# A change to a kernel

A Trainium2 kernel in Tile. Each change is traced through the code before it is run; then its result is given, and at the end why.

## The inputs

From the reference program:

~~~python
D_MODEL = 1024
BATCH = 1
SEQ = 512
DEPTH = 2
CHUNK = 64
N_MIXERS = 2
N_SB_LAYERS = (DEPTH + 1) // 2
N_RG_LAYERS = DEPTH // 2
SB_HEADS = 16
SB_HEAD_DIM = D_MODEL // SB_HEADS
Q_BLOCK = 128
RG_WIDTH = D_MODEL
RG_BLOCKS = 16
RG_BLOCK_DIM = RG_WIDTH // RG_BLOCKS
RG_CONV = 4
RG_C = 8.0
D_FF = 4 * D_MODEL
EPS = 1e-6
kernel_name = 'hybrid_stickbreak_rglru_encoder'
_drawn_inputs = setup_inputs
def setup_inputs(seed: int = 0) -> dict:
    key = jax.random.key(seed)
    ks = jax.random.split(key, 20)
    f32 = jnp.float32
    res_scale = (2.0 * DEPTH) ** -0.5
    x = jax.random.normal(ks[0], (BATCH, SEQ, D_MODEL), f32)
    norm_mix = 1.0 + 0.02 * jax.random.normal(ks[1], (DEPTH, D_MODEL), f32)
    norm_mlp = 1.0 + 0.02 * jax.random.normal(ks[2], (DEPTH, D_MODEL), f32)
    mlp_w1 = jax.random.normal(ks[3], (DEPTH, D_MODEL, D_FF), f32) * D_MODEL ** -0.5
    mlp_w2 = jax.random.normal(ks[4], (DEPTH, D_FF, D_MODEL), f32) * (D_FF ** -0.5 * res_scale)
    sb_w_qkv = jax.random.normal(ks[5], (N_SB_LAYERS, D_MODEL, 3 * D_MODEL), f32) * D_MODEL ** -0.5
    sb_w_o = jax.random.normal(ks[6], (N_SB_LAYERS, D_MODEL, D_MODEL), f32) * (D_MODEL ** -0.5 * res_scale)
    rg_w_in = jax.random.normal(ks[7], (N_RG_LAYERS, D_MODEL, 2 * RG_WIDTH), f32) * D_MODEL ** -0.5
    rg_conv_w = jax.random.normal(ks[8], (N_RG_LAYERS, RG_CONV, RG_WIDTH), f32) * RG_CONV ** -0.5
    rg_conv_b = 0.01 * jax.random.normal(ks[9], (N_RG_LAYERS, RG_WIDTH), f32)
    rg_w_a = jax.random.normal(ks[10], (N_RG_LAYERS, RG_BLOCKS, RG_BLOCK_DIM, RG_BLOCK_DIM), f32) * RG_BLOCK_DIM ** -0.5
    rg_b_a = 0.01 * jax.random.normal(ks[11], (N_RG_LAYERS, RG_WIDTH), f32)
    rg_w_x = jax.random.normal(ks[12], (N_RG_LAYERS, RG_BLOCKS, RG_BLOCK_DIM, RG_BLOCK_DIM), f32) * RG_BLOCK_DIM ** -0.5
    rg_b_x = 0.01 * jax.random.normal(ks[13], (N_RG_LAYERS, RG_WIDTH), f32)
    u = jax.random.uniform(ks[14], (N_RG_LAYERS, RG_WIDTH), f32, 0.9, 0.999)
    s = u ** (1.0 / RG_C)
    rg_lambda = jnp.log(s) - jnp.log1p(-s)
    rg_w_o = jax.random.normal(ks[15], (N_RG_LAYERS, RG_WIDTH, D_MODEL), f32) * (RG_WIDTH ** -0.5 * res_scale)
    norm_final = 1.0 + 0.02 * jax.random.normal(ks[16], (D_MODEL,), f32)
    return {'x': x, 'norm_mix': norm_mix, 'norm_mlp': norm_mlp, 'mlp_w1': mlp_w1, 'mlp_w2': mlp_w2,
            'sb_w_qkv': sb_w_qkv, 'sb_w_o': sb_w_o, 'rg_w_in': rg_w_in, 'rg_conv_w': rg_conv_w,
            'rg_conv_b': rg_conv_b, 'rg_w_a': rg_w_a, 'rg_b_a': rg_b_a, 'rg_w_x': rg_w_x,
            'rg_b_x': rg_b_x, 'rg_lambda': rg_lambda, 'rg_w_o': rg_w_o, 'norm_final': norm_final}
def setup_inputs(seed=0):
    import zlib
    import numpy as np
    out = dict(_drawn_inputs(seed))
    spreads = {}
    factors = {'norm_mix': 4.687,
     'norm_mlp': 3.514,
     'rg_conv_b': 13.136,
     'rg_b_a': 64.0,
     'rg_b_x': 51.19,
     'norm_final': 8.1}
    for name, (base, spread) in spreads.items():
        noise = np.random.default_rng([zlib.crc32(name.encode()), seed]).standard_normal(out[name].shape)
        drawn = base * np.exp(spread * noise) if base else spread * noise
        out[name] = __import__('jax').numpy.asarray(drawn.astype(out[name].dtype))
    for name, factor in factors.items():
        out[name] = (out[name] * factor).astype(out[name].dtype)
    return out
~~~

## The kernel

This version passes the check below. Parts that the changes do not touch are left out, as marked.

~~~python
from contextlib import ExitStack, nullcontext
from itertools import chain, count, islice
import numpy as np
import concourse.bass as bass
import concourse.tile as tile
from concourse import mybir
from concourse.masks import make_identity
from concourse._compat import with_exitstack
F32 = mybir.dt.float32
F32R = mybir.dt.float32r
AF = mybir.ActivationFunctionType
ALU = mybir.AluOpType
PSUM = bass.MemoryType.PSUM
P = 128
S = 512
D = 1024
C = D // P
DFF = 4096
H = 16
HD = 64
EPS = 1e-6
# ... lines 22 to 37 stand in the diff
    ctx: ExitStack,
    tc: tile.TileContext,
    xT: bass.AP,
    cols: bass.AP,
    w_qk: bass.AP,
    w_v: bass.AP,
    w_so: bass.AP,
    w_in: bass.AP,
    w_gate: bass.AP,
    w_ro: bass.AP,
    w_m1: bass.AP,
    w_m2: bass.AP,
    w_last: bass.AP,
    g_final: bass.AP,
    out: bass.AP,
):
    nc = tc.nc
    V, A, G, PE = nc.vector, nc.scalar, nc.gpsimd, nc.tensor
    const = ctx.enter_context(tc.tile_pool(name="const", bufs=1))
    wpool = ctx.enter_context(tc.tile_pool(name="wpool", bufs=4))
    work = ctx.enter_context(tc.tile_pool(name="work", bufs=2))
    psum = ctx.enter_context(tc.tile_pool(name="psum", bufs=2, space=PSUM))
    TAGS = ("acc", "acc", "t", "t", "o", "o")
    turn = [0]
    def bank(tag=None):
        if tag is None:
            tag = TAGS[turn[0] % len(TAGS)]
            turn[0] += 1
        return psum.tile([P, S], F32, tag=tag, name=f"ps_{tag}")
    def f(ap):
        return ap.bitcast(F32)
    colt = const.tile([P, cols.shape[1]], F32, tag="colt", name="colt")
    def col(name):
        o, n = COLS[name]
        return colt[:, o : o + n]
    ones = const.tile([P, P], F32, tag="ones", name="ones")
    V.memset(ones, 1.0)
    ident = const.tile([P, P], F32, tag="ident", name="ident")
    make_identity(nc, ident)
    eps_t = const.tile([P, 1], F32, tag="eps", name="eps_t")
    V.memset(eps_t, EPS)
    A.activation(work.tile([P, 1], F32, tag="rt", name="early"), eps_t, AF.Sqrt)
    xgh = const.tile([P, C, S], F32R, tag="xgh", name="xgh")
    xgl = const.tile([P, C, S], F32R, tag="xgl", name="xgl")
    bh = const.tile([P, C, S], F32R, tag="bh", name="bh")
    bl = const.tile([P, C, S], F32R, tag="bl", name="bl")
    def halves(gname, c, xc):
        g = col(gname)[:, c : c + 1]
        A.activation(xgh[:, c, :], xc, AF.Identity, scale=g)
        V.scalar_tensor_tensor(xgl[:, c, :], xc, g, f(xgh[:, c, :]), ALU.mult, ALU.subtract)
    def inv_rms(ps):
        r = work.tile([P, S], F32, tag="r", name="r")
        A.activation(r, ps, AF.Sqrt, bias=eps_t, scale=1.0 / D)
        V.reciprocal(r, r)
        return r
    class Squares:
        def __init__(self):
            self.acc = work.tile([P, S], F32, tag="ssq", name="ssq", bufs=1)
        def chunk(self, c, xc):
            if c == 0:
                A.activation(self.acc, xc, AF.Square)
            else:
                sq = work.tile([P, S], F32, tag="sq", name="sq")
                A.activation(sq, xc, AF.Square)
                G.tensor_tensor(self.acc, self.acc, sq, ALU.add)
        def inv_rms(self):
            ps = bank("z")
            PE.matmul(ps, ones, self.acc, start=True, stop=True)
            return inv_rms(ps)
    def slab_parts(src, cuts):
# ... lines 108 to 116 stand in the diff
            V.tensor_tensor(wl[:, k, :], raw[:, k, :], f(wh[:, k, :]), ALU.subtract)
        return wh, wl, fetch, part
    wpools = [wpool]
    slabs = count()
    def slab(src, cut=1, ks=range(C)):
        raw = wpool.tile([P, C, P], F32, tag="raw", name="raw", bufs=3)
        k = slice(ks.start, ks.stop)
        nc.sync.dma_start(out=raw[:, k, :], in_=src[:, k, :])
        pool = wpools[next(slabs) % len(wpools)]
        wh = pool.tile([P, C, P], F32R, tag="wh", name="wh")
        wl = pool.tile([P, C, P], F32R, tag="wl", name="wl")
        for i in range(cut):
            k = slice(ks.start + i * len(ks) // cut, ks.start + (i + 1) * len(ks) // cut)
            A.copy(wh[:, k, :], raw[:, k, :])
            V.tensor_tensor(wl[:, k, :], raw[:, k, :], f(wh[:, k, :]), ALU.subtract)
        return wh, wl
    def three(ps, ah, al, wh, wl, start, stop):
        PE.matmul(ps, wh, ah, start=start, stop=False)
        PE.matmul(ps, wl, ah, start=False, stop=False)
        PE.matmul(ps, wh, al, start=False, stop=stop)
    def dense(src, ah, al, tag=None, halves=None, ks=range(C)):
        wh, wl = halves or slab(src, ks=ks)
        ps = bank(tag)
        for k in ks:
            three(ps, ah[:, k, :], al[:, k, :], wh[:, k, :], wl[:, k, :], k == ks[0], k == ks[-1])
        return ps
    NB = S // P
# ... lines 144 to 149 stand in the diff
        actx.enter_context(tc.manual_schedule(engines={mybir.EngineType.PE}))
        later = sp.tile([P, S], F32, tag="later", name="later")
        G.memset(later, 0.0)
        G.affine_select(
            later[:, S - P :], later[:, S - P :], pattern=[[-1, P]], compare_op=ALU.is_gt,
            fill=1.0, base=0, channel_multiplier=1,
        )
        scans = []
        for i in range(3):
            sc = sp.tile([P, S + 1], F32, tag=f"scan{i}", name=f"scan{i}")
            G.memset(sc[:, S : S + 1], 1.0)
            scans.append(sc)
        lasts = []
        for i in range(2):
            both = []
            for nm in ("h", "l"):
                t = sp.tile([P, 2 * P], F32R, tag=f"last{nm}{i}", name=f"last{nm}{i}")
                G.memset(f(t[:, :P]), 0.0)
                both.append(t)
# ... lines 169 to 180 stand in the diff
            xh = hp.tile([P, S], F32R, tag=f"{tag}h", name=f"{tag}h", bufs=1)
            xl = hp.tile([P, S], F32R, tag=f"{tag}l", name=f"{tag}l", bufs=1)
            A.copy(xh, x)
            V.tensor_tensor(xl, x, f(xh), ALU.subtract)
# ... lines 185 to 201 stand in the diff
                    then(pair, ps)
                yield
# ... lines 204 to 270 stand in the diff
                for k in range(C):
                    wh, wl = (u[:, k % 4, :] for u in ws[k // 4])
                    PE.matmul(ps, xgh[:, k, ts], wh, start=k == 0, stop=False)
                    PE.matmul(ps, xgh[:, k, ts], wl, start=False, stop=False)
                    PE.matmul(ps, xgl[:, k, ts], wh, start=False, stop=k == C - 1)
                    if k == C - 1:
                        vt = hp.tile([P, 4, P], F32R, tag=f"v{t}", name=f"v{t}")
                        pv = ps.rearrange("p (h d) -> p h d", h=4)
                        rc = norm["rc"][:, t : t + 1]
                        A.activation(vt[:, :, :HD], pv, AF.Identity, scale=rc)
                        V.scalar_tensor_tensor(
                            vt[:, :, HD:], pv, rc, f(vt[:, :, :HD]), ALU.mult, ALU.subtract
                        )
                        v[m, t] = vt
                    if k % 2:
                        yield
        def so_part(c):
            wh, wl = slab(w_so[c], ks=range(EARLY))
            ps = bank("acc")
            for k in range(EARLY):
                three(ps, bh[:, k, :], bl[:, k, :], wh[:, k, :], wl[:, k, :], k == 0, k == EARLY - 1)
                if k == EARLY - 1:
                    early[c] = work.tile([P, S], F32, tag="early", name="early")
                    A.copy(early[c], ps)
                yield
        def so_steps(c, tag):
            wh, wl = slab(w_so[c], CUT)
            ps = bank(tag)
            so[c] = ps, wh, wl
            for k in range(C - 2):
                three(ps, bh[:, k, :], bl[:, k, :], wh[:, k, :], wl[:, k, :], k == 0, False)
                yield
        def so_more(c, k):
# ... lines 304 to 309 stand in the diff
                for qb in range(NB):
                    n = (qb + 1) * P
                    nn = max(n, 2 * P)
                    lhsT = q[pair][j][:, qb * P : n]
# ... lines 314 to 323 stand in the diff
                        fill=0.0, base=0, channel_multiplier=1,
                    )
                    sc = scans[turns[0] % 3]
                    turns[0] += 1
                    V.tensor_tensor_scan(
                        sc[:, S - n : S][:, ::-1], keep[:, :n][:, ::-1], later[:, S - n :][:, ::-1],
                        1.0, ALU.mult, ALU.max,
                    )
                    G.tensor_tensor(wt, wt, sc[:, S - n + 1 : S + 1], ALU.mult)
# ... lines 333 to 339 stand in the diff
                tr = bank("t")
                for qb in range(kb, NB):
                    PE.transpose(
                        tr[:, (qb - kb) * P : (qb - kb + 1) * P],
                        w[pair, j, qb][:, kb * P : (kb + 1) * P], ident,
                    )
                if kb < NB - 1:
                    th = hp.tile([P, S], F32R, tag="th", name="th", bufs=3)
                    tl = hp.tile([P, S], F32R, tag="tl", name="tl", bufs=3)
                    dh, dl, q0 = th[:, :n], tl[:, :n], kb * P
                    ready[j, kb] = dh, dl, q0
                else:
                    mh, ml = lasts[j]
                    dh, dl, q0 = mh[:, P:], ml[:, P:], (kb - 1) * P
                    ready[j, kb] = mh, ml, q0
                A.copy(dh, tr[:, :n])
                V.tensor_tensor(dl, tr[:, :n], f(dh), ALU.subtract)
            def times(j, kb):
                if kb == 0:
                    po[j] = bank("o")
                mh, ml, q0 = ready[j, kb]
                vt = v[pair // 2, kb][:, pair % 2 * 2 + j, :]
                PE.matmul(po[j][:, q0:], vt, mh, start=kb == 0, stop=False)
                PE.matmul(po[j][:, q0:], vt, ml, start=False, stop=kb == NB - 1)
                if kb == NB - 1:
                    tmp = hp.tile([HD, S], F32, tag="otmp", name="otmp", bufs=1)
                    A.copy(tmp, po[j][HD:, :])
                    V.tensor_tensor(o[half[j], :], po[j][:HD, :], tmp, ALU.add)
            order = [(j, kb) for j in range(2) for kb in range(NB)]
            for i, g in enumerate(order):
                turn(*g)
                yield
                if i > 1:
                    times(*order[i - 2])
                    yield
            for g in order[-2:]:
                times(*g)
                yield
            A.copy(bh[:, pair, :], o)
            G.tensor_tensor(bl[:, pair, :], o, f(bh[:, pair, :]), ALU.subtract)
# ... lines 380 to 385 stand in the diff
                values = v_steps(p // 2)
            fill += qk(p)
            if p == 1:
                fill += [(v_steps(0), 2 * C)]
            else:
                fill += [(islice(values, C), C)]
        fill += [(so_part(c), EARLY) for c in (4, 5)]
# ... lines 393 to 406 stand in the diff
            (start + i * span / n, x, i)
            for x, (gen, n, start, span) in enumerate(chains) for i in range(n)
# ... lines 409 to 416 stand in the diff
                done += 1
        for _, x, _ in due[done:]:
# ... lines 419 to 452 stand in the diff
            ps = dense(w_m1[layer, q4 * C + c], xgh, xgl)
            if r is None:
                r = sq.inv_rms()
            t = mp.tile([P, S], F32, tag="t", name="t", bufs=3)
            V.scalar_tensor_tensor(t, ps, 0.0, r, ALU.max, ALU.mult)
            A.activation(bh[:, c, :], t, AF.Square)
            u = mp.tile([P, S], F32, tag="u", name="u")
            G.tensor_tensor(u, t, t, ALU.mult)
            G.tensor_tensor(bl[:, c, :], u, f(bh[:, c, :]), ALU.subtract)
        return r
    wctx = ExitStack()
    wpools[:] = [wpool, wpool, wctx.enter_context(tc.tile_pool(name="wmore", bufs=2))]
    with tc.tile_pool(name="mlp0", bufs=2) as mp:
        r = None
        for q4 in range(NQ):
            r = up(mp, 0, q4, r, sq)
            if q4 < NQ - 1:
                for c in range(C):
                    add_x(c, dense(w_m2[0, q4 * C + c], bh, bl))
            else:
                sq = residual(w_m2[0, q4 * C : (q4 + 1) * C], "mix1")
    with ExitStack() as rctx:
        rp1 = rctx.enter_context(tc.tile_pool(name="rp1", bufs=1))
        rp2 = rctx.enter_context(tc.tile_pool(name="rp2", bufs=2))
        rctx.enter_context(tc.manual_schedule(engines={mybir.EngineType.PE}))
        lam = col("lam")
# ... lines 479 to 483 left out
        V.tensor_scalar(ab, lam, -1.0, None, ALU.mult)
        V.tensor_tensor(ab, ab, lam, ALU.max)
        A.activation(pp, ab, AF.Sigmoid, scale=-1.0)
        V.tensor_scalar(den, pp, -1.0, 2.0, ALU.mult, ALU.add)
        V.reciprocal(den, den)
        V.tensor_tensor(s1, pp, den, ALU.mult)
        V.tensor_tensor(s2, s1, s1, ALU.mult)
        V.tensor_scalar(pl, s2, 1.0 / 17, 1.0 / 15, ALU.mult, ALU.add)
        for n in (13, 11, 9, 7, 5, 3, 1):
            V.tensor_tensor(pl, pl, s2, ALU.mult)
            V.tensor_scalar(pl, pl, 1.0 / n, None, ALU.add)
        V.tensor_tensor(pl, pl, s1, ALU.mult)
        V.tensor_scalar(den, lam, -1.0, 0.0, ALU.mult, ALU.max)
        V.scalar_tensor_tensor(c8, pl, 2.0, den, ALU.mult, ALU.add)
        V.tensor_scalar(c4, c8, RG_C * 0.5, None, ALU.mult)
        V.tensor_scalar(c8, c8, -RG_C, None, ALU.mult)
        graws = []
        for i in range(2):
            t = rp1.tile([P, 2, P], F32, tag=f"graw{i}", name=f"graw{i}")
            G.memset(t, 0.0)
            graws.append(t)
        def gate_weights(c):
            raw = graws[c % 2]
            for j in range(2):
                a = slice(j * HD, (j + 1) * HD)
                nc.sync.dma_start(out=raw[a, :, a], in_=w_gate[a, c])
            wh = rp2.tile([P, 2, P], F32R, tag="gh", name="gh", bufs=3)
            wl = rp2.tile([P, 2, P], F32R, tag="gl", name="gl", bufs=3)
            A.copy(wh, raw)
            V.tensor_tensor(wl, raw, f(wh), ALU.subtract)
            return wh, wl
# ... lines 515 to 517 left out
        def after(act):
            return tc.issue_after(act.ins) if act is not None else nullcontext()
        xc, aa, om, z, hs, gin = {}, {}, {}, {}, {}, {}
        turns = [0, 0]
        def dense_in(i):
            nonlocal r
            ps = dense(w_in[i], xgh, xgl, tag=("acc", "t")[turns[0] % 2])
            turns[0] += 1
            if r is None:
                r = sq.inv_rms()
            return ps
        def conv(c):
# ... lines 530 to 535 left out
            x0 = xc[c]
# ... lines 537 to 547 left out
        def gates(c):
# ... lines 549 to 551 left out
            for i in range(2):
                pi = bank("oozz"[turns[1] % 4])
                turns[1] += 1
                PE.matmul(pi, gh[:, i, :], xch, start=True, stop=False)
                PE.matmul(pi, gl[:, i, :], xch, start=False, stop=False)
                PE.matmul(pi, gh[:, i, :], xcl, start=False, stop=True)
                pg.append(pi)
            with after(mark):
                A.activation(aa[c], pg[0], AF.Sigmoid, bias=col("b_a")[:, c : c + 1])
                sig = A.activation(om[c], pg[1], AF.Sigmoid, bias=col("b_x")[:, c : c + 1])
            V.tensor_tensor(xc[c], om[c], xc[c], ALU.mult)
        def recur(chunks):
            nonlocal mark
            for c in chunks:
                a0 = rp2.tile([P, S], F32, tag="a0", name="a0")
                th = rp2.tile([P, S], F32, tag="tanh", name="tanh")
                with after(sig):
                    ex = A.activation(th, aa[c], AF.Tanh, scale=c4[:, c : c + 1])
                with after(ex):
                    ex = A.activation(a0, aa[c], AF.Exp, scale=c8[:, c : c + 1])
                V.scalar_tensor_tensor(a0, a0, 1.0, th, ALU.add, ALU.mult)
                G.tensor_scalar(aa[c], a0, -1.0, 1.0, ALU.mult, ALU.add)
                V.scalar_tensor_tensor(om[c], a0, 2.0, a0, ALU.subtract, ALU.mult)
            for c in chunks:
                with after(ex):
                    mark = A.activation(om[c], om[c], AF.Sqrt, scale=-1.0)
                V.tensor_tensor(xc[c], xc[c], om[c], ALU.mult)
                V.tensor_tensor_scan(om[c], aa[c], xc[c], 0.0, ALU.mult, ALU.add)
                hs[c] = om[c]
        def gate(c):
            ps = dense_in(c)
            z[c] = rp1.tile([P, S], F32, tag="z", name="z", bufs=6)
            V.tensor_tensor(z[c], ps, r, ALU.mult)
        def gated(chunks):
            for c in chunks:
                with after(mark):
                    A.activation(z[c], z[c], AF.Gelu_apprx_tanh)
                V.tensor_tensor(z[c], hs[c], z[c], ALU.mult)
                A.copy(bh[:, c, :], z[c])
                G.tensor_tensor(bl[:, c, :], z[c], f(bh[:, c, :]), ALU.subtract)
# ... lines 592 to 598 left out
        ):
            what(c)
        begun = {}
        for c in range(4):
            wh, wl = slab(w_ro[c])
            begun[c] = bank("oozz"[c]), wh, wl
        for k in range(C):
            for c in range(4):
                ps, wh, wl = begun[c]
                three(ps, bh[:, k, :], bl[:, k, :], wh[:, k, :], wl[:, k, :], k == 0, k == C - 1)
    sq = residual(w_ro, "mlp1", begun)
    wctx.close()
    wpools[:] = [wpool]
    with tc.tile_pool(name="mlp1", bufs=2) as mp, tc.tile_pool(name="last", bufs=1) as lp, \
            tc.tile_pool(name="lastw", bufs=5) as lw:
        r = None
        for q4 in range(NQ - 1):
            r = up(mp, 1, q4, r, sq)
            for c in range(C):
                add_x(c, dense(w_m2[1, q4 * C + c], bh, bl))
        gb = lp.tile([P, D], F32, tag="gb", name="gb")
        nc.sync.dma_start(out=gb, in_=g_final.broadcast_to([P, D]))
        up(mp, 1, NQ - 1, r, sq)
        xt = lp.tile([P, NB, D], F32, tag="xt", name="xt")
        for t in range(NB):
            for h in range(2):
# ... lines 625 to 631 stand in the diff
        bias = lp.tile([P, NB], F32, tag="bias", name="bias")
        for h in range(2):
            ws = []
            for k in range(C // 2):
                raw = wpool.tile([P, C, P], F32, tag="raw", name="raw", bufs=3)
                nc.sync.dma_start(out=raw, in_=w_last[h, k])
                wh = lw.tile([P, C, P], F32R, tag="wh", name="wh")
                A.copy(wh, raw)
                wl = lw.tile([P, C, P], F32R, tag="wl", name="wl")
                V.tensor_tensor(wl, raw, f(wh), ALU.subtract)
                ws.append([t.rearrange("p (k f) e -> p k (f e)", k=2) for t in (wh, wl)])
            for t in range(NB):
                ts = slice(t * P, (t + 1) * P)
                final = h == 1 and t == NB - 1
                units = [(0, 2 * P), (2 * P, S)] if final else [(0, S)]
                for i, (e0, e1) in enumerate(units):
                    ps = bank()[:, : e1 - e0]
                    for k in range(C):
                        wh, wl = (w[:, k % 2, e0:e1] for w in ws[k // 2])
                        PE.matmul(ps, bh[:, k, ts], wh, start=k == 0, stop=False)
                        PE.matmul(ps, bh[:, k, ts], wl, start=False, stop=False)
                        PE.matmul(ps, bl[:, k, ts], wh, start=False, stop=k == C - 1)
                    y = xt[:, t, h * S + e0 : h * S + e1]
                    g = gb[:, h * S + e0 : h * S + e1]
                    V.tensor_tensor(y, y, ps, ALU.add)
                    junk = work.tile([P, S], F32, tag="sq", name="junk")
                    A.activation(junk[:, : e1 - e0], y, AF.Square, accum_out=ss[:, t, h + i : h + i + 1])
                    if i + 1 < len(units):
                        V.tensor_tensor(ss[:, t, 0:1], ss[:, t, 0:1], ss[:, t, 1:2], ALU.add)
                    if h == 0 or i + 1 < len(units):
                        G.tensor_tensor(y, y, g, ALU.mult)
                if h == 0:
                    continue
                rt = work.tile([P, 1], F32, tag="rt", name="rt")
                V.tensor_scalar(bias[:, t : t + 1], ss[:, t, 0:1], 1.0 / D, EPS, ALU.mult, ALU.add)
                last = len(units)
                A.activation(
                    rt, ss[:, t, last : last + 1], AF.Sqrt, bias=bias[:, t : t + 1], scale=1.0 / D
                )
                V.reciprocal(rt, rt)
                y = xt[:, t, :]
                A.activation(y[:, :S], y[:, :S], AF.Copy, scale=rt)
                nc.sync.dma_start(out=out[ts, :S], in_=y[:, :S])
                e0 = S + units[-1][0]
                V.scalar_tensor_tensor(y[:, e0:], y[:, e0:], rt, gb[:, e0:], ALU.mult, ALU.mult)
                if final:
                    V.tensor_scalar(y[:, S:e0], y[:, S:e0], rt, None, ALU.mult)
                nc.sync.dma_start(out=out[ts, S:], in_=y[:, S:])
COLS = {}
_n = 0
for _name, _w in (
    ("mix0", C), ("mix1", C), ("mlp0", C), ("mlp1", C), ("conv", 4 * C),
# ... lines 684 to 687 left out
def _slabs(w):
    k, n = w.shape
    w = w.reshape(k // D, C, P, n // P, P).transpose(0, 3, 2, 1, 4)
# ... lines 691 to 693 left out
def kernel(**inputs):
# ... lines 695 to 698 left out
    cols = [
# ... lines 700 to 703 left out
    arrays = {
        "xT": np.ascontiguousarray(g["x"][0].T.reshape(C, P, S).transpose(1, 0, 2)),
        "cols": np.ascontiguousarray(np.concatenate([_col(v) for v in cols], axis=1)),
# ... lines 707 to 724 left out
    args = [
        nc.dram_tensor(f"in_{k}", a.shape, mybir.dt.from_np(a.dtype), kind="ExternalInput").ap()
        for k, a in arrays.items()
    ]
    args.append(nc.dram_tensor("out_0", (S, D), F32, kind="ExternalOutput").ap())
# ... lines 730 to 733 left out
~~~

## The check

Each version is built for the chip and then run in the instruction-level simulator with its race detector on. The run must end, and the outputs must be finite and agree with the reference within bounds. A version can fail by a data race, a semaphore race, a deadlock, NaN or inf, wrong values, a read of memory that it has not written, or a refusal by the build. The simulator fills memory that was never written with NaN and refuses most reads of bytes that still belong to an earlier tile. Tile gives a tile its slot at its first write; tiles of one tag take their slots in the order in which the code first writes them, while other ready work may be reordered; a deadlock over slots is found when the kernel is built.

## Change 1, to the kernel above

~~~diff
--- before.py
+++ after.py
@@ -22,16 +22,19 @@
 RG_C = 8.0
 SCALE = HD ** -0.5
 START = [
-    ("x", 0), ("q", 0), ("k", 0), ("x", 1), ("x", 2), ("q", 1), ("x", 3), ("k", 1),
-    ("x", 4), ("q", 2), ("x", 5), ("k", 2), ("x", 6), ("x", 7),
+    ("x", 0), ("q", 0), ("k", 0), ("s", 0), ("x", 1), ("q", 1), ("k", 1), ("x", 2), ("s", 1), ("x", 3),
+    ("s", 2), ("x", 4), ("q", 2), ("k", 2), ("x", 5), ("x", 6), ("x", 7), ("n", 0), ("n", 1), ("s", 3),
+    ("s", 4), ("s", 5), ("s", 6), ("s", 7),
 ]
 FIRST = [(0, 0), (0, 1), (1, 0), (1, 1), *((i, k) for k in range(2, C) for i in range(2))]
 WARM = 10
 CUT = 2
-PACE = 24
+PACE = 23.7
 SCORE0, SCORES = 12, 19
-VAL0, VALS = 39, 21
-BROAD = 4
+VAL0, VALS = 35, 21
+LESS = 4
+SUMS = 4
+BROAD = 8
 EARLY = 5
 @with_exitstack
 def hybrid_encoder(
@@ -108,9 +111,9 @@
         raw = wpool.tile([P, C, P], F32, tag="raw", name="raw", bufs=3)
         wh = wpool.tile([P, C, P], F32R, tag="wh", name="wh")
         wl = wpool.tile([P, C, P], F32R, tag="wl", name="wl")
-        def fetch(i):
+        def fetch(i, queue=nc.sync):
             k = slice(*cuts[i : i + 2])
-            A.dma_start(out=raw[:, k, :], in_=src[:, k, :])
+            queue.dma_start(out=raw[:, k, :], in_=src[:, k, :])
         def part(i):
             k = slice(*cuts[i : i + 2])
             A.copy(wh[:, k, :], raw[:, k, :])
@@ -144,6 +147,10 @@
     PAIRS = H // 2
     half = [slice(0, HD), slice(HD, P)]
     so, early = {}, {}
+    home = ctx.enter_context(tc.tile_pool(name="home", bufs=1))
+    HOMES = (*(("keep", 4),) * 4, *(("w3", 3),) * 3, ("osum", 1))
+    def home_tile(tag, n, name):
+        return home.tile([P, S], F32, tag=tag, name=name, bufs=n)
     with ExitStack() as actx:
         hp = actx.enter_context(tc.tile_pool(name="hp", bufs=2))
         sp = actx.enter_context(tc.tile_pool(name="sp", bufs=1))
@@ -169,12 +176,12 @@
             lasts.append(both)
         q, kh, kl, v, w = {}, {}, {}, {}, {}
         norm = {}
-        def stacked(tag, parts, queue=nc.sync):
+        def stacked(tag, parts):
             both = []
             for j in range(2):
                 t = hp.tile([P, S], F32R, tag=f"{tag}{j}", name=f"{tag}{j}")
                 for a, part in zip(half, parts):
-                    queue.dma_start(out=f(t[a, :]), in_=f(part[half[j], :]))
+                    nc.sync.dma_start(out=f(t[a, :]), in_=f(part[half[j], :]))
                 both.append(t)
             return both
         def parted(x, tag):
@@ -185,17 +192,30 @@
             return xh, xl
         def q_halves(pair, ps):
             q[pair] = stacked("q", parted(ps, "x"))
+        def first_halves(pq, pk):
+            qh, ql = parted(pq, "x")
+            h = hp.tile([P, S], F32R, tag="th", name="th", bufs=3)
+            l = hp.tile([P, S], F32R, tag="tl", name="tl", bufs=3)
+            A.copy(h, pk)
+            V.tensor_tensor(l, pk, f(h), ALU.subtract)
+            q[0], kh[0], kl[0] = [], [], []
+            for j in range(2):
+                for tag, two, to in (("q", (qh, ql), q), ("kh", (h, h), kh), ("kl", (l, l), kl)):
+                    t = hp.tile([P, S], F32R, tag=f"{tag}{j}", name=f"{tag}{j}")
+                    for a, part in zip(half, two):
+                        nc.sync.dma_start(out=f(t[a, :]), in_=f(part[half[j], :]))
+                    to[0].append(t)
         def k_halves(pair, ps):
             ks = hp.tile([P, S], F32, tag="ks", name="ks", bufs=1)
             V.tensor_tensor(ks, ps, norm["r"], ALU.mult)
             h, l = parted(ks, "x")
-            kh[pair] = stacked("kh", (h, h), nc.sync if pair else A)
+            kh[pair] = stacked("kh", (h, h))
             kl[pair] = stacked("kl", (l, l))
         def xg_step(ps, k, wh, wl):
             three(ps, xgh[:, k, :], xgl[:, k, :], wh[:, k, :], wl[:, k, :], k == 0, k == C - 1)
-        def qk_steps(i, pair, then):
-            wh, wl = slab(w_qk[i, pair], CUT)
-            ps = bank("acc")
+        def qk_steps(i, pair, then, halves=None, tag="acc"):
+            wh, wl = halves or slab(w_qk[i, pair], CUT)
+            ps = bank(tag)
             for k in range(C):
                 xg_step(ps, k, wh, wl)
                 if k == C - 1:
@@ -204,67 +224,72 @@
         warm = bank("z")
         for _ in range(WARM):
             PE.matmul(warm[:, :P], ones, ones, start=True, stop=True)
-        xcs = [
-            hp.tile([P, S], F32, tag=tag, name="x0", bufs=n)
-            for tag, n in (*(("keep", 4),) * 4, *(("w3", 3),) * 3, ("osum", 1))
-        ]
+        xcs = [home_tile(tag, n, "x0") for tag, n in HOMES]
         parts = [slab_parts(w_qk[i, 0], (0, 2, 4, 8)) for i in range(2)]
+        parts.append(slab_parts(w_qk[0, 1], (0, 4, 8)))
         first = [bank("acc") for _ in range(2)]
-        for i in range(3):
-            for j in range(2):
-                parts[j][2](i)
-        for c in range(C):
-            nc.sync.dma_start(out=xcs[c], in_=xT[:, c, :])
-            if c == 0:
-                nc.sync.dma_start(out=colt, in_=cols)
-        for kind, i in START:
-            if kind == "x":
-                halves("mix0", i, xcs[i])
-            else:
-                parts["qk".index(kind)][3](i)
-        for i, k in FIRST:
-            xg_step(first[i], k, *parts[i][:2])
-        q_halves(0, first[0])
+        sums = work.tile([P, S], F32, tag="ssq", name="ssq", bufs=1)
         odd = hp.tile([P, S], F32, tag="ks", name="odd", bufs=1)
-        ssq = Squares()
-        for c in range(0, C, 2):
-            ssq.chunk(c, xcs[c])
-            if c == 0:
-                A.activation(odd, xcs[1], AF.Square)
-            else:
-                sq = work.tile([P, S], F32, tag="sq", name="sq")
-                A.activation(sq, xcs[c + 1], AF.Square)
-                V.tensor_tensor(odd, odd, sq, ALU.add)
-        V.tensor_tensor(ssq.acc, ssq.acc, odd, ALU.add)
+        sqs = [sums, odd, *(sc[:, :S] for sc in scans)]
+        sqs += [work.tile([P, S], F32, tag=tag, name="sq") for tag in ("sq", "sq", "r")]
+        others = {getattr(mybir.EngineType, e) for e in ("Activation", "DVE", "Pool", "SP")}
+        with tc.manual_schedule(engines=others):
+            for i in range(2):
+                for j in range(2):
+                    parts[j][2](i, A)
+            for c in range(C):
+                nc.sync.dma_start(out=xcs[c], in_=xT[:, c, :])
+                if c == 0:
+                    nc.sync.dma_start(out=colt, in_=cols)
+                if c == 4:
+                    for j in range(2):
+                        parts[j][2](2)
+            for i in range(2):
+                parts[2][2](i)
+            for kind, c in START:
+                if kind == "x":
+                    halves("mix0", c, xcs[c])
+                elif kind != "s":
+                    parts["qkn".index(kind)][3](c)
+                else:
+                    A.activation(sqs[c], xcs[c], AF.Square)
+                    if c > 1:
+                        e, acc = ((G, sums), (V, odd))[c % 2]
+                        e.tensor_tensor(acc, acc, sqs[c], ALU.add)
+            V.tensor_tensor(sums, sums, odd, ALU.add)
+            for i, k in FIRST:
+                xg_step(first[i], k, *parts[i][:2])
+            first_halves(*first)
         def inverse():
             pc = bank("z")
             for t in range(NB):
                 PE.matmul(
-                    pc[:, t : t + 1], ssq.acc[:, t * P : (t + 1) * P], ones[:, 0:1],
+                    pc[:, t : t + 1], sums[:, t * P : (t + 1) * P], ones[:, 0:1],
                     start=True, stop=True,
                 )
             rc, rp, rn = (work.tile([P, NB], F32, tag=n, name=n, bufs=1) for n in ("rc", "rp", "rn"))
-            A.activation(rc, pc[:, :NB], AF.Sqrt, bias=eps_t, scale=1.0 / D)
-            V.reciprocal(rc, rc)
             diag = work.tile([P, S], F32, tag="sq", name="diag")
-            for t in range(NB):
-                V.tensor_scalar(diag[:, t * P : (t + 1) * P], ident, rc[:, t : t + 1], None, ALU.mult)
-            V.tensor_scalar(rp, rc, SCALE, None, ALU.mult)
-            V.tensor_scalar(rn, rc, -SCALE, None, ALU.mult)
+            with tc.high_priority():
+                norm["root"] = A.activation(rc, pc[:, :NB], AF.Sqrt, bias=eps_t, scale=1.0 / D)
+                V.reciprocal(rc, rc)
+                for t in range(NB):
+                    ts = slice(t * P, (t + 1) * P)
+                    V.tensor_scalar(diag[:, ts], ident, rc[:, t : t + 1], None, ALU.mult)
+                V.tensor_scalar(rp, rc, SCALE, None, ALU.mult)
+                V.tensor_scalar(rn, rc, -SCALE, None, ALU.mult)
             norm.update(rc=rc, rp=rp, rn=rn)
             yield
             pr = bank("z")
             PE.matmul(pr, ones, diag, start=True, stop=True)
             r = work.tile([P, S], F32, tag="r", name="r")
-            A.copy(r, pr)
+            with tc.high_priority():
+                A.copy(r, pr)
             norm["r"] = r
-            k_halves(0, first[1])
             yield
         def v_steps(m, tags=("acc",) * NB):
-            ws = [
-                [t.rearrange("p (k two) f -> p k (two f)", two=2) for t in slab(w_v[m, i], CUT)]
-                for i in range(2)
-            ]
+            with nullcontext() if m else tc.issue_after(norm["root"].ins):
+                ws = [slab(w_v[m, i], CUT) for i in range(2)]
+            ws = [[t.rearrange("p (k two) f -> p k (two f)", two=2) for t in u] for u in ws]
             for t in range(NB):
                 ts = slice(t * P, (t + 1) * P)
                 ps = bank(tags[t])[:, : 2 * P]
@@ -304,6 +329,32 @@
             ps, wh, wl = so[c]
             three(ps, bh[:, k, :], bl[:, k, :], wh[:, k, :], wl[:, k, :], False, k == C - 1)
             yield
+        def so_late(c, tag, k0):
+            ps = bank(tag)
+            so[c] = ps, *late[c]
+            for k in range(k0, C - 1):
+                wh, wl = late[c]
+                three(ps, bh[:, k, :], bl[:, k, :], wh[:, k, :], wl[:, k, :], k == k0, False)
+                yield
+        class Spread:
+            def __init__(self, tiles, k0):
+                self.tiles = [t.rearrange("p (k f) -> p k f", f=P) for t in tiles]
+                self.k0 = k0
+            def __getitem__(self, at):
+                k = at[1] - self.k0
+                return self.tiles[k // 4][:, k % 4, :]
+        def late_slab(c, k0, tags):
+            raw = wpool.tile([P, C, P], F32, tag="raw", name="raw", bufs=3)
+            nc.sync.dma_start(out=raw[:, k0:, :], in_=w_so[c][:, k0:, :])
+            n = (C - k0 + 3) // 4
+            tiles = [hp.tile([P, S], F32R, tag=t, name=t) for t in tags]
+            for i in range(n):
+                a, b = k0 + 4 * i, min(k0 + 4 * i + 4, C)
+                h, l = (t[:, : (b - a) * P].rearrange("p (k f) -> p k f", f=P) for t in tiles[i::n])
+                A.copy(h, raw[:, a:b, :])
+                V.tensor_tensor(l, raw[:, a:b, :], f(h), ALU.subtract)
+            late[c] = Spread(tiles[:n], k0), Spread(tiles[n:], k0)
+        late = {}
         turns = [0]
         def score_steps(pair):
             for j in range(2):
@@ -314,10 +365,14 @@
                     z = bank("z")
                     PE.matmul(z[:, :nn], lhsT, kh[pair][j][:, :nn], start=True, stop=False)
                     PE.matmul(z[:, :nn], lhsT, kl[pair][j][:, :nn], start=False, stop=True)
-                    keep = hp.tile([P, S], F32, tag="keep", name="keep", bufs=4)
-                    wt = hp.tile([P, n], F32, tag=f"w{qb}", name=f"w{qb}", bufs=3)
+                    keep = home_tile("keep", 4, "keep")
+                    pool = home if qb == NB - 1 else hp
+                    wt = pool.tile([P, n], F32, tag=f"w{qb}", name=f"w{qb}", bufs=3)
+                    if pair == 0:
+                        V.tensor_tensor(keep[:, :n], z[:, :n], norm["r"][:, :n], ALU.mult)
+                        z = keep
+                    A.activation(wt, z[:, :n], AF.Sigmoid, scale=norm["rp"][:, qb : qb + 1])
                     A.activation(keep[:, :n], z[:, :n], AF.Sigmoid, scale=norm["rn"][:, qb : qb + 1])
-                    A.activation(wt, z[:, :n], AF.Sigmoid, scale=norm["rp"][:, qb : qb + 1])
                     t = wt[:, qb * P : n]
                     G.affine_select(
                         t, t, pattern=[[-1, P]], compare_op=ALU.is_gt,
@@ -333,7 +388,7 @@
                     w[pair, j, qb] = wt
                     yield
         def value_steps(pair):
-            o = hp.tile([P, S], F32, tag="osum", name="osum", bufs=1)
+            o = home_tile("osum", 1, "osum")
             po, ready = {}, {}
             def turn(j, kb):
                 n = S - kb * P
@@ -380,6 +435,11 @@
             yield
         fill = []
         def qk(pair):
+            if pair == 1:
+                return [
+                    (qk_steps(0, pair, q_halves, parts[2][:2], "t"), C),
+                    (qk_steps(1, pair, k_halves, None, "o"), C),
+                ]
             return [(qk_steps(1, pair, k_halves), C), (qk_steps(0, pair, q_halves), C)]
         for p in range(1, PAIRS):
             if p > 1 and p % 2 == 0:
@@ -393,14 +453,16 @@
         fill += [(so_steps(c, "acc"), C - 2) for c in (0, 1)]
         fill += [(so_steps(c, "z"), C - 2) for c in (2, 3)]
         fill += [(so_more(c, C - 2), 1) for c in range(4)]
+        LATE = sum(n for _, n in fill)
+        fill += [(so_late(4, "t", EARLY), 2), (so_late(5, "t", EARLY), 2), (so_late(6, "o", 0), C - 1)]
         chains = []
         for p in range(PAIRS):
+            less = LESS * (p == PAIRS - 1)
             chains += [
-                [score_steps(p), 8, SCORE0 + PACE * p, SCORES],
-                [value_steps(p), 17, VAL0 + PACE * p, VALS],
+                [score_steps(p), 8, SCORE0 + PACE * p, SCORES - less],
+                [value_steps(p), 17, VAL0 + PACE * p, VALS - less],
             ]
         inv = inverse()
-        next(inv)
         steps = chain(*(g for g, _ in fill))
         n_fill = sum(n for _, n in fill)
         due = sorted(
@@ -409,8 +471,19 @@
         )
         done = 0
         for i in range(n_fill):
+            if i == LATE - 26:
+                late_slab(4, EARLY, ("kh0", "kl0"))
+                late_slab(5, EARLY, ("kh1", "kl1"))
+            if i == LATE - 14:
+                late_slab(6, 0, ("q0", "q1", "kh0", "kh1"))
+            if i == LATE:
+                x = [home_tile(tag, n, "x") for tag, n in HOMES[:7]]
+                for c in range(7):
+                    nc.sync.dma_start(out=x[c], in_=xT[:, c, :])
+                for c in early:
+                    G.tensor_tensor(x[c], x[c], early[c], ALU.add)
             next(steps)
-            if i == BROAD:
+            if i in (SUMS, BROAD):
                 next(inv)
             while done < len(due) and due[done][0] < i + 1:
                 next(chains[due[done][1]][0])
@@ -419,34 +492,23 @@
             next(chains[x][0])
         for gen in (steps, *(c[0] for c in chains)):
             assert next(gen, None) is None
-        k = C - 1
-        so_next = {}
-        for c0 in (0, 2):
-            for c in (c0, c0 + 1):
-                ps, wh, wl = so[c]
-                PE.matmul(ps, wh[:, k, :], bh[:, k, :], start=False, stop=False)
-                PE.matmul(ps, wl[:, k, :], bh[:, k, :], start=False, stop=False)
-            for c in (c0, c0 + 1):
-                ps, wh, wl = so[c]
-                PE.matmul(ps, wh[:, k, :], bl[:, k, :], start=False, stop=True)
-                so_next[c + 4] = slab(w_so[c + 4], CUT, range(EARLY if c + 4 in early else 0, C))
-    xpool = ctx.enter_context(tc.tile_pool(name="xpool", bufs=1))
-    x = xpool.tile([P, C, S], F32, tag="x", name="x")
-    for c in range(C):
-        nc.sync.dma_start(out=x[:, c, :], in_=xT[:, c, :])
+        for c in range(C - 1):
+            for _ in so_more(c, C - 1):
+                pass
+            if c == 0:
+                so_next = {C - 1: slab(w_so[C - 1], CUT)}
+        x.append(home_tile(*HOMES[7], "x"))
+        nc.sync.dma_start(out=x[7], in_=xT[:, 7, :])
     def add_x(c, ps):
-        V.tensor_tensor(x[:, c, :], x[:, c, :], ps, ALU.add)
-    for c in early:
-        G.tensor_tensor(x[:, c, :], x[:, c, :], early[c], ALU.add)
-    def residual(srcs, gname, begun={}, ready={}, early={}):
+        V.tensor_tensor(x[c], x[c], ps, ALU.add)
+    def residual(srcs, gname, begun={}, ready={}):
         sq = Squares()
         for c in range(C):
-            ks = range(EARLY if c in early else 0, C)
-            add_x(c, begun[c][0] if c in begun else dense(srcs[c], bh, bl, None, ready.get(c), ks))
-            halves(gname, c, x[:, c, :])
-            sq.chunk(c, x[:, c, :])
+            add_x(c, begun[c][0] if c in begun else dense(srcs[c], bh, bl, halves=ready.get(c)))
+            halves(gname, c, x[c])
+            sq.chunk(c, x[c])
         return sq
-    sq = residual(w_so, "mlp0", so, so_next, early)
+    sq = residual(w_so, "mlp0", so, so_next)
     NQ = DFF // D
     def up(mp, layer, q4, r, sq):
         for c in range(C):
@@ -625,7 +687,7 @@
                 pt = bank("z")
                 for c in range(4):
                     PE.transpose(
-                        pt[:, c * P : (c + 1) * P], x[:, 4 * h + c, t * P : (t + 1) * P], ident
+                        pt[:, c * P : (c + 1) * P], x[4 * h + c][:, t * P : (t + 1) * P], ident
                     )
                 A.copy(xt[:, t, h * S : (h + 1) * S], pt)
         ss = lp.tile([P, NB, 3], F32, tag="ss", name="ss")
~~~

### Trace

1. Hunks in order.
- START, PACE, VAL0, LESS, SUMS, BROAD: the emission schedule.
- `slab_parts.fetch`: a queue argument.
- Pool `home`: tags keep×4, w3×3, osum×1, each [128,512] F32.
- `first_halves`: pair 0 k is split unscaled, through th/tl.
- `qk_steps`: takes ready halves and a bank tag.
- Opening: manual order on four engines, squares into `sqs`.
- `inverse`: high priority, no `k_halves(0)`.
- `v_steps`: `issue_after`.
- `so_late`, `Spread`, `late_slab`: tags kh/kl/q, banks t/o.
- `score_steps`: home tiles, pair 0 multiplied by r.
- Fill tail: `LATE`, x as a list of home tiles.
- End: `so_more(c, C-1)`, `residual`, transposes on `x[4*h+c]`.

2. Opening coverage. START holds x 0..7, s 0..7, q and k 0..2, n 0..1. The cuts (0,2,4,8) give three q/k parts and (0,4,8) two n parts. All are fetched: indices 0 and 1 on the ACT queue, index 2 on SP at c==4, n after the loop. Every `part(i)` has a written `raw`. The three raws fit bufs=3; wh/wl use 3 of 4.

3. Squares. `sqs` has 2+3+3 = 8 entries. s0 writes `sums`, s1 writes `odd`, c=2 adds to `sums` on G, c=3 to `odd` on V, c=7 to `odd`. The last V add merges them. Does a square damage a scan's seed column? `sc[:, :S]` covers 0..511 and the memset is at column 512. The sq,sq,r tiles are distinct slots, since sq and r have two each.

4. Pair 0 numerics. `first_halves` stores q as (qh, ql), kh as (h,h), kl as (l,l), the same stacking as `stacked`. The key factor is absent from k, so the score needs it: `V.tensor_tensor(keep, z, norm["r"][:, :n], mult)`. r is ones.T @ diag, so each column holds its key's inverse rms. Then `wt` is computed from keep before keep is overwritten in place. The swapped order of the two sigmoids is therefore needed and right. One PSUM and one SBUF input are legal on VectorE.

5. Is norm set in time? `next(inv)` runs at i=4 and i=8. score(0) begins at 12, k_halves(1) runs at i=15 and v_steps(0) starts at i=16 reading `norm["root"]`. All come later. The root activation waits on pc, which on PE follows the warm-up matmuls, the `FIRST` steps and steps k=0..4 of `qk_steps(0,1)`, fed by the q, k and n parts emitted before; the `issue_after` edge closes no cycle.

6. Fill length. qk: 7×16 = 112. v: 16 + 6×8 = 64, giving 176. so_part: 10, giving 186. so_steps: 24, giving 210. so_more: 4, so LATE = 214. so_late: 2+2+7 = 11, so n_fill = 225. `so_late(4)` loops k=5,6 and `so_late(6)` loops 0..6, matching the counts.

7. Chains. score(7): start 12+165.9 = 177.9, span 15, last at 191.0. value(7): start 200.9, span 17, steps at 200.9+j, last 216.9. Does `for _, x, _ in due[done:]` rebind the list x to an integer? All due values are below 225, so the tail is empty and x stays a list.

8. Taking x's slots at i=214: would a later score tile need keep or w3? The last keep and w3 allocations are at 191. The last w3 reader is `turn(1,3)`, step index 12, at 212.9, emitted in i=212. So both tags have all their readers in program order before the x DMAs. osum is live until 216.9, but only HOMES[:7] is taken; x[7] comes after the loops and waits for the copies out of `o`.

9. Mid-run slots. value(0) at 35 needs v[0], done at i=31. value(2) at 82.4 needs v[1], done at 79. value(4) at 129.8 needs v[2], done at 127. value(6) at 177.2 needs v[3], done at 175. w tiles, bufs=3: score(1) j=1 qb=3 at 52.3 needs w[0,0,3], freed by turn(0,3) at 39.9. score(7) j=1 qb=0 at 185.4 needs w[6,0,0], freed at 177.2. kh of pair 7 at i=159 needs pair 5's slot; score(5) ends near 147.

10. late_slab. At i=188, kh0/kl0 and kh1/kl1 take the slots of pair 6, whose scores are done. At i=200, slab 6 takes q0/q1 (pair 6's) and kh0/kh1 (pair 7's); score(7) ended at i=191, so those slots are releasable. c=4: n=(3+3)//4=1, h in kh0, l in kl0, 384 columns; `Spread` maps k=5..7 to 0..2, all written. c=6: n=2, tiles[0::2] = q0, kh0 and tiles[1::2] = q1, kh1; high halves are tiles[:2], low are tiles[2:]. Consistent.

11. PSUM. Tags acc, t, o, z have two banks each, eight in all. so 0,1 use acc; 2,3 use z from i=198 after scores end at 191; 4,5 use t from 214 after the last turn at 212; 6 uses o from 218 after the last `times` at 215.9. Each group has its own bank, so `start` at its first k clears nobody else's bits, as the Trainium skill's "PSUM — Partial Sum Buffer" says of a bank's bits. c=7 in `residual` uses acc, after add_x(0) reads so[0].

12. Sums. c=0..3: k 0..5, then 6, then 7. c=4,5: k 0..4 in `early`, added by G to x (SBUF only), then 5,6,7. c=6: 0..6, 7. Readers of bh: k=5 first at 191, pair 5 done by 173.3; k=6 first at 210, pair 6 done by 197; k=7 after all chains. Complete.

13. wpool. so0..so3 hold all four wh slots; `slab(w_so[7])` is emitted after `so_more(0, 7)`, so a slot comes free without a cycle. This replaces four slabs and no wait is lost.

14. Space. home is 8×2 KiB = 16 KiB. hp loses the same 16 KiB during attention, and xpool's 16 KiB disappears afterwards. No growth.

15. High priority on `A.copy(r, pr)`: pr follows one step of `qk_steps(1,1)` on PE, whose slab copies must come first. The scheduler takes ready work only, so the copy cannot pass those for k 0..3, which that step needs. How nested `manual_schedule` contexts combine is not stated by the Trainium skill; nothing printed needs more than program order, which step 2 to 5 show to be feasible.

16. Weighing: no fault found. The riskiest new access is x over the keep/w3 slots while value(7) is still running; it is closed by turn(1,3) at 212.9 before `if i == LATE` at 214. The forecast is a pass, with residual doubt on builder scheduling details.

Verdict before the run: it passes the check (chance of passing: 85 in 100).

### Result

The version passed the check.

## Why change 1 passed

A near version read memory that it had not written, or went out of bounds:

~~~text
RuntimeError: Attempt to read data for psum tensor ps_acc_141 (id: 2) accessed memory that's uninitialized
~~~

From that version to this one:

~~~diff
--- before.py
+++ after.py
@@ -258,7 +258,7 @@
                         e.tensor_tensor(acc, acc, sqs[c], ALU.add)
             V.tensor_tensor(sums, sums, odd, ALU.add)
+            for i, k in FIRST:
+                xg_step(first[i], k, *parts[i][:2])
             first_halves(*first)
-        for i, k in FIRST:
-            xg_step(first[i], k, *parts[i][:2])
         def inverse():
             pc = bank("z")
@@ -271,5 +271,5 @@
             diag = work.tile([P, S], F32, tag="sq", name="diag")
             with tc.high_priority():
-                A.activation(rc, pc[:, :NB], AF.Sqrt, bias=eps_t, scale=1.0 / D)
+                norm["root"] = A.activation(rc, pc[:, :NB], AF.Sqrt, bias=eps_t, scale=1.0 / D)
                 V.reciprocal(rc, rc)
                 for t in range(NB):
@@ -288,8 +288,7 @@
             yield
         def v_steps(m, tags=("acc",) * NB):
-            ws = [
-                [t.rearrange("p (k two) f -> p k (two f)", two=2) for t in slab(w_v[m, i], CUT)]
-                for i in range(2)
-            ]
+            with nullcontext() if m else tc.issue_after(norm["root"].ins):
+                ws = [slab(w_v[m, i], CUT) for i in range(2)]
+            ws = [[t.rearrange("p (k two) f -> p k (two f)", two=2) for t in u] for u in ws]
             for t in range(NB):
                 ts = slice(t * P, (t + 1) * P)
~~~

The easiest place to break is the end of the opening. `first_halves(*first)` reads both `acc` banks: `parted(pq, "x")` for the queries, then `A.copy(h, pk)` and `V.tensor_tensor(l, pk, f(h), ALU.subtract)` for the keys. Only `xg_step(first[i], k, *parts[i][:2])` fills those banks. Tile takes its dependencies from the order in which the code traces the accesses, so a read traced before any write has no producer to wait for.

In the passing version `for i, k in FIRST:` stands before `first_halves(*first)`, inside the same `with`. `FIRST` has 4 + 6 × 2 = 16 entries, k = 0 to 7 for each bank, so both groups are complete before either is read.

The near version called `first_halves(*first)` first and ran the loop after the block. Its message names a `ps_acc` tensor whose data is uninitialized, which fits that order. The message does not name the reading instruction; it is likely the first copy in `parted`. The other differing lines add `norm["root"]` and an `issue_after` edge for the value slabs. They order instructions and write no PSUM, so they would not supply the missing data; neither edit was run alone.

The deciding rule, that program order defines producer and reader, is the code's use of Tile; the message confirms the unwritten read. The Trainium skill is not needed for it.

On a chip. No chip run of this version is shown, and a pass in the simulator leaves that open.

The trace in hindsight. The forecast was right. The counts recompute: `LATE` = 214, `n_fill` = 225, the last score step at 191.0, `turn(1,3)` at 212.9, the last value step at 216.9. The gap is the near version's fault: step 4 checks what `first_halves` stores, but no step asks whether `FIRST` fills the `acc` banks before it. Step 15 nevertheless leans on "step 2 to 5" for the feasibility of program order. Steps 7 to 13 close the slot, bank and accumulation risks of the late output projection. The pass settles step 15's doubt for the build: the nested `manual_schedule` and `high_priority` gave no deadlock.

To carry over. When a change moves the first matmuls and the function that splits their PSUM results, check in traced order that every matmul into each bank stands before the call that reads it, also across the end of a `with` block.
